# A change to a kernel

A Trainium2 kernel in Tile. Each change is traced through the code before it is run; then its result is given, and at the end why.

## The inputs

From the reference program:

~~~python
D_MODEL = 1024
BATCH = 1
SEQ = 1024
DEPTH = 2
DEC_BATCH = 8
DEC_SEQ = 1
PAST_LEN = 1024
PAGE_SIZE = 128
N_META = 16
HEAD_DIM = 64
ATT_WIDTH = D_MODEL // 2
ATT_HEADS = ATT_WIDTH // HEAD_DIM
ATT_KV_HEADS = ATT_HEADS // 4
KV_WIDTH = ATT_KV_HEADS * HEAD_DIM
WINDOW = 128
ATT_BLOCK = 128
ROPE_THETA = 10000.0
S5_WIDTH = D_MODEL // 4
S5_GROUP_CH = 16
S5_GROUPS = S5_WIDTH // S5_GROUP_CH
S5_STATE = 64
SSD_WIDTH = D_MODEL // 4
SSD_HEAD_DIM = 64
SSD_HEADS = SSD_WIDTH // SSD_HEAD_DIM
SSD_GROUPS = 2
SSD_STATE = 64
SSD_CONV = 4
SSD_CHUNK = 128
SSD_CONV_DIM = SSD_WIDTH + 2 * SSD_GROUPS * SSD_STATE
MIX_WIDTH = ATT_WIDTH + S5_WIDTH + SSD_WIDTH
N_IN = ATT_WIDTH + 2 * KV_WIDTH + S5_WIDTH + SSD_WIDTH + SSD_CONV_DIM + SSD_HEADS
FFN_HIDDEN = ((8 * D_MODEL + 3 * 256 - 1) // (3 * 256)) * 256
NORM_EPS = 1e-6
kernel_name = "hymba_swa_s5_ssd_decoder_step"
F32 = jnp.float32
_first_inputs = setup_inputs
_narrow_inputs = setup_inputs
~~~

The reference program's inputs, by name, type and shape:

~~~text
x_prompt: float32 [1, 1024, 1024]
x_sample: float32 [8, 1, 1024]
cache_k: float32 [2, 8, 128, 2, 64]
cache_v: float32 [2, 8, 128, 2, 64]
state_s5_re: float32 [2, 8, 16, 64]
state_s5_im: float32 [2, 8, 16, 64]
state_ssd_conv: float32 [2, 8, 3, 512]
state_ssd: float32 [2, 8, 4, 64, 64]
meta_tokens: float32 [16, 1024]
ln1_g: float32 [2, 1024]
w_in: float32 [2, 1024, 1796]
attn_sinks: float32 [2, 8]
attn_out_g: float32 [2, 512]
s5_a_re: float32 [2, 16, 64]
s5_a_im: float32 [2, 16, 64]
s5_log_dt: float32 [2, 16]
s5_b_re: float32 [2, 16, 64, 16]
s5_b_im: float32 [2, 16, 64, 16]
s5_c_re: float32 [2, 16, 16, 64]
s5_c_im: float32 [2, 16, 16, 64]
s5_d: float32 [2, 256]
s5_glu_w: float32 [2, 256, 256]
s5_glu_b: float32 [2, 256]
s5_out_g: float32 [2, 256]
ssd_conv_w: float32 [2, 4, 512]
ssd_conv_b: float32 [2, 512]
ssd_dt_bias: float32 [2, 4]
ssd_a_log: float32 [2, 4]
ssd_d: float32 [2, 4]
ssd_norm_g: float32 [2, 256]
w_out: float32 [2, 1024, 1024]
ln2_g: float32 [2, 1024]
w_gate: float32 [2, 1024, 2816]
w_up: float32 [2, 1024, 2816]
w_down: float32 [2, 2816, 1024]
lnf_g: float32 [1024]
~~~

## The kernel

This version passes the check below. Parts that the changes do not touch are left out, as marked.

~~~python
import math
from contextlib import ExitStack
import concourse.bass as bass
import concourse.tile as tile
from concourse import mybir
F32 = mybir.dt.float32
F32R = mybir.dt.float32r
BF16 = mybir.dt.bfloat16
AF = mybir.ActivationFunctionType
ALU = mybir.AluOpType
AX = mybir.AxisListType
PSUM = bass.MemoryType.PSUM
DRAM = bass.MemoryType.DRAM
D = 1024
NMETA = 16
SEQ = 1024
NDEC = 8
NTOK = NMETA + SEQ + NDEC
DEPTH = 2
FH = 2816
NHID = FH // 128
TH = (528, 520)
T0 = (0, 528)
NPR = (528, 512)
CH = (((0, 264), (264, 528)), ((0, 264), (264, 520)))
CHN = (((16, 272), (272, 528)), CH[1])
NK8 = (66, 64)
HGROUPS = ((0, 8), (8, 16), (16, 22))
EPS = 1e-6
MT = ["xs0", "xs1", "B", "C", "dt", "u0", "u1", "k", "v", "q0", "q1", "q2", "q3", "z0", "z1"]
def build(ctx, tc, A):
    nc = tc.nc
    V, S, G, PE = nc.vector, nc.scalar, nc.gpsimd, nc.tensor
    cst = ctx.enter_context(tc.tile_pool(name="cst", bufs=1))
    hlp = ctx.enter_context(tc.tile_pool(name="hlp", bufs=8))
    hhp = ctx.enter_context(tc.tile_pool(name="hhp", bufs=8))
    wp = ctx.enter_context(tc.tile_pool(name="wp", bufs=3))
    stp = ctx.enter_context(tc.tile_pool(name="stp", bufs=3))
    ftp = ctx.enter_context(tc.tile_pool(name="ftp", bufs=2))
    slp = ctx.enter_context(tc.tile_pool(name="slp", bufs=29))
    smp = ctx.enter_context(tc.tile_pool(name="smp", bufs=16))
    kvp = ctx.enter_context(tc.tile_pool(name="kvp", bufs=1))
    big = ctx.enter_context(tc.tile_pool(name="big", bufs=2, space=PSUM))
    mxp = ctx.enter_context(tc.tile_pool(name="mxp", bufs=6, space=PSUM))
    drp = ctx.enter_context(tc.tile_pool(name="drp", bufs=1, space=DRAM))
    uid = [0]
    def nm(s):
        uid[0] += 1
        return f"{s}_{uid[0]}"
    lend = {"from": "s", "half": None, "psum": "o"}
    PSB = {"o": 3, "a": 3}
    def slot():
        if lend["from"] == "hl":
            t = lend["half"]
            if t is not None:
                lend["half"] = None
                return t
            t = hlp.tile([128, 2, 528], F32R, tag="hl", name=nm("hs"))
            lend["half"] = t[:, 1].bitcast(F32)
            return t[:, 0].bitcast(F32)
        return slp.tile([128, 528], F32, tag="s", name=nm("s"))
    def together(*jobs):
        alive = list(jobs)
        while alive:
            for job in list(alive):
                g, lend["from"], lend["psum"] = job
                if next(g, job) is job:
                    alive.remove(job)
        lend.update({"from": "s", "half": None, "psum": "o"})
    def steps(g, n):
        for _ in range(n):
            next(g, None)
    def one_by_one(*jobs):
        for g in jobs:
            together((g, "s", "o"))
    def small():
        return smp.tile([128, 64], F32, tag="m" + lend["psum"], name=nm("m"), bufs=8)
    def pbig():
        return big.tile([128, 512], F32, tag="b", name=nm("pb"))
    def pmx():
        return mxp.tile([128, 512], F32, tag="x" + lend["psum"], name=nm("px"), bufs=PSB[lend["psum"]])
    def dram(shape, s):
        return drp.tile(shape, F32, tag=nm("d" + s), name=nm("d" + s))
    def const(shape, s, dt=F32):
        return cst.tile(shape, dt, tag=nm("c" + s), name=nm("c" + s))
    def load(out, in_):
        nc.sync.dma_start(out=out, in_=in_)
    evn = [0]
    def evac(out, in_):
        evn[0] += 1
        if evn[0] % 2:
            S.copy(out, in_)
        else:
            V.tensor_copy(out, in_)
    ident = const([128, 128], "id")
    tri = const([128, 128], "tri")
    kvsel = const([64, 128], "kvs")
    pk = const([128, A["pack"].shape[1]], "pack")
    identb = const([128, 128], "idb", BF16)
    maskb = const([128, 256], "mkb", BF16)
    ones = const([128, 128], "ones")
    V.memset(ones, 1.0)
    epst = const([128, 1], "eps")
    V.memset(epst, EPS)
    kz = const([128, 2, 656], "kz")
    hz = const([128, 2, 4, 2, 67], "hz")
    sz = const([128, 2, 8, 2, 8], "sz")
    for t in (kz, hz, sz):
        G.memset(t, 0.0)
    po = PACK_OFF
    def load_consts():
        load(ident, A["ident"])
        load(tri, A["tri"])
        load(kvsel, A["kvsel"])
        mf = slot()
        load(mf[:, 0:256], A["mask"])
        V.tensor_copy(identb, ident)
        V.tensor_copy(maskb, mf[:, 0:256])
    def par(name, l=None):
        o, n = po[name]
        if l is None:
            return pk[:, o:o + n]
        n //= DEPTH
        return pk[:, o + l * n:o + (l + 1) * n]
    x = [None, None]
    def load_x(hf):
        x[hf] = [slp.tile([128, 528], F32, tag="s", name=nm("x")) for k in range(8)]
        for c0, c1 in CH[hf]:
            for k in range(8):
                load(x[hf][k][:, c0:c1], A["xt"][k, :, T0[hf] + c0:T0[hf] + c1])
    def weights(src, nk):
        raw = wp.tile([128, 8, 128], F32, tag="wr", name=nm("wr"), bufs=2)
        with tc.high_priority(offset=3000):
            load(raw[:, 0:nk], src)
        wh = wp.tile([128, 8, 128], F32R, tag="wh", name=nm("wh"))
        S.copy(wh[:, 0:nk], raw[:, 0:nk])
        wl = wp.tile([128, 8, 128], F32R, tag="wl", name=nm("wl"))
        V.tensor_sub(wl[:, 0:nk], raw[:, 0:nk], wh[:, 0:nk].bitcast(F32))
        return wh, wl
    def split(dst, cols, src, view=None):
        h, l = dst[:, 0, cols], dst[:, 1, cols]
        if view is not None:
            h, l = view(h), view(l)
        S.copy(h, src)
        V.tensor_sub(l, src, h.bitcast(F32))
    def mm3(ps, w, acts, c0, c1):
        wh, wl = w
        n = len(acts)
        for k in range(n):
            ah, al = acts[k][:, 0, c0:c1], acts[k][:, 1, c0:c1]
            PE.matmul(ps, wh[:, k, :], ah, start=(k == 0), stop=False)
            PE.matmul(ps, wh[:, k, :], al, start=False, stop=False)
            PE.matmul(ps, wl[:, k, :], ah, start=False, stop=(k == n - 1))
    def rstd_of(tiles, c0, c1, nfeat, scale2, out=None):
        n = c1 - c0
        acc = None
        for t in tiles:
            sq = ftp.tile([128, 264], F32, tag="sq", name=nm("sq"), bufs=3)
            S.activation(sq[:, :n], t[:, c0:c1], AF.Square)
            if acc is None:
                acc = sq
            else:
                G.tensor_tensor(acc[:, :n], acc[:, :n], sq[:, :n], ALU.add)
        ps = pmx()
        PE.matmul(ps[:, :n], ones, acc[:, :n], start=True, stop=True)
        rs = ftp.tile([128, 264], F32, tag="rs", name=nm("rs")) if out is None else out
        S.activation(rs[:, :n], ps[:, :n], AF.Sqrt, bias=epst[:, 0:1], scale=scale2 / nfeat)
        V.reciprocal(rs[:, :n], rs[:, :n])
        return rs
    def norm_split(tiles, chunks, nfeat, gains, outs):
        for c0, c1 in chunks:
            n = c1 - c0
            rs = rstd_of(tiles, c0, c1, nfeat, 1.0)
            for i, t in enumerate(tiles):
                xn = ftp.tile([128, 264], F32, tag="xn", name=nm("xn"))
                V.scalar_tensor_tensor(xn[:, :n], t[:, c0:c1], gains[:, i:i + 1], rs[:, :n], ALU.mult, ALU.mult)
                split(outs[i], slice(c0, c1), xn[:, :n])
    def norm_inplace(tiles, chunks, nfeat, gains, scale2=1.0):
        for c0, c1 in chunks:
            n = c1 - c0
            rs = rstd_of(tiles, c0, c1, nfeat, scale2)
            for i, t in enumerate(tiles):
                V.scalar_tensor_tensor(t[:, c0:c1], t[:, c0:c1], gains[:, i:i + 1], rs[:, :n], ALU.mult, ALU.mult)
    def hl():
        return hlp.tile([128, 2, 528], F32R, tag="hl", name=nm("hl"))
    def hh():
        return hhp.tile([128, 2, 528], F32R, tag="hh", name=nm("hh"))
    def chunks_of(l, hf):
        return CH[hf] if l + 1 < DEPTH else CHN[hf]
    P = {}
    for l in range(DEPTH):
        for hf in range(2):
            T = TH[hf]
# ... lines 194 to 197 left out
            P[l, hf, "ud"] = dram([2, 128, NDEC], "ud")
            P[l, hf, "q"] = dram([4, 128, T], "q")
            P[l, hf, "mixa"] = dram([4, 128, T], "mixa")
            for j in range(4):
                P[l, hf, f"mix{j}"] = P[l, hf, "mixa"][j]
            for j in range(4, 8):
                P[l, hf, f"mix{j}"] = dram([128, T], "mix")
    def in_norm(l, hf, new):
        xn = [new() for _ in range(8)]
        g = par("ln1", l)
        rs = slot()
        for c0, c1 in CH[hf]:
            for k, t in enumerate(x[hf]):
                h, lo = xn[k][:, 0, c0:c1], xn[k][:, 1, c0:c1]
                S.activation(h, t[:, c0:c1], AF.Copy, scale=g[:, k:k + 1])
                V.scalar_tensor_tensor(lo, t[:, c0:c1], g[:, k:k + 1], h.bitcast(F32), ALU.mult, ALU.subtract)
            rstd_of(x[hf], c0, c1, D, 1.0, rs[:, c0:c1])
        return xn, rs
    def in_proj(l, hf, xr):
        xn, rs = xr
        T = TH[hf]
        nk = NK8[hf]
        for mi, name in enumerate(MT):
            w = weights(A["w_in"][l, mi], 8)
            st = stp.tile([128, 528], F32, tag="st", name=nm("st"))
            for c0, c1 in CH[hf]:
                n = c1 - c0
                ps = pbig()
                mm3(ps[:, :n], w, xn, c0, c1)
                if name == "dt":
                    V.tensor_mul(st[0:4, c0:c1], ps[0:4, :n], rs[0:4, c0:c1])
                elif name[0] == "u":
                    e = min(c1, NPR[hf])
                    sv = st[:, 0:8 * nk].rearrange("p (s k) -> p k s", s=8)
                    by8 = lambda t: t.rearrange("p (k s) -> p k s", s=8)
                    V.tensor_mul(sv[:, c0 // 8:e // 8, :], by8(ps[:, :e - c0]), by8(rs[:, c0:e]))
                    if e < c1:
                        V.tensor_mul(st[:, e:c1], ps[:, e - c0:n], rs[:, e:c1])
                else:
                    V.tensor_mul(st[:, c0:c1], ps[:, :n], rs[:, c0:c1])
            with tc.high_priority(offset=3000):
                if name == "dt":
                    load(P[l, hf, "dt"], st[0:4, :T])
                elif name[0] == "u":
                    load(P[l, hf, "u"][int(name[1])], st[:, :8 * nk])
                    if T > 8 * nk:
                        load(P[l, hf, "ud"][int(name[1])], st[:, 8 * nk:T])
                elif name[0] == "q":
                    load(P[l, hf, "q"][int(name[1])], st[:, :T])
                else:
                    load(P[l, hf, name], st[:, :T])
            yield
    S5 = {}
    def s5_prep(l):
# ... lines 252 to 254 left out
        def t8():
            cnt[0] += 1
            return sc[:, cnt[0] - 1, :]
        def mul(a, b, o=None):
            o = t8() if o is None else o
            V.tensor_mul(o, a, b)
            return o
        def add(a, b, o=None):
            o = t8() if o is None else o
            V.tensor_add(o, a, b)
            return o
        def sub(a, b, o=None):
            o = t8() if o is None else o
            V.tensor_sub(o, a, b)
            return o
        def ts(a, s1, s2, o0, o1, o=None):
            o = t8() if o is None else o
            V.tensor_scalar(o, a, s1, s2, o0, o1)
            return o
        def stt(a, s, b, o0, o1, o=None):
            o = t8() if o is None else o
            V.scalar_tensor_tensor(o, a, s, b, o0, o1)
            return o
        are, aim = par("are", l), par("aim", l)
        dt = t8()
        S.activation(dt, par("ldt", l), AF.Exp)
        mag = mul(dt, are)
        S.activation(mag, mag, AF.Exp)
# ... lines 283 to 287 left out
        c1 = 6.28125
# ... lines 289 to 296 left out
        def horner(cs):
            q = t8()
            V.tensor_scalar_mul(q, z, cs[-1])
            for c in cs[-2::-1]:
                V.scalar_tensor_tensor(q, q, c, z, ALU.add, ALU.mult)
            return q
# ... lines 303 to 311 left out
        pw = cst.tile([128, 2, 9, 8], F32, tag=f"pw{l}", name=f"pw{l}")
# ... lines 313 to 319 left out
        def cmul(ar, ai, br, bi, orr, oi):
            mul(ar, br, t1)
            mul(ai, bi, t2)
            sub(t1, t2, orr)
            mul(ar, bi, t1)
            mul(ai, br, t2)
            add(t1, t2, oi)
# ... lines 327 to 331 left out
        add(den, t1, den)
        V.reciprocal(den, den)
        xr = t8()
        V.tensor_scalar_add(xr, pr[1], -1.0)
# ... lines 336 to 352 left out
        def b16(t):
            return t.unsqueeze(2).to_broadcast([128, 8, 16])
# ... lines 355 to 391 left out
        r8 = cst.tile([128, 8], F32, tag=f"r8{l}", name=f"r8{l}")
# ... lines 393 to 424 left out
            def pb(e, t, n):
                return t[:, e, 0:n, p:p + 2].rearrange("p d a -> p a d").unsqueeze(2).to_broadcast([128, 2, 16, n])
            def cb_(t, n):
                return t[:, p:p + 2, :].unsqueeze(3).to_broadcast([128, 2, 16, n])
# ... lines 429 to 477 left out
    def s5(l, hf):
        tabs, tabr, dV, dW, dT, pw, r8 = S5[l]
        nk = NK8[hf]
        T = TH[hf]
# ... lines 482 to 487 left out
        if dec:
            s0 = kvp.tile([128, 2, 8, 8], F32, tag="s5st", name=nm("s5st"))
# ... lines 490 to 492 left out
            hn = kvp.tile([128, 2, 8, 8], F32, tag="s5hn", name=nm("s5hn"))
        car = kvp.tile([128, 2, 8], F32, tag=f"s5car{hf}", name=nm("s5car"))
        ys = []
        for r in range(2):
# ... lines 497 to 501 left out
            ut = kvp.tile([128, 8, 80], F32, tag="ut", name=nm("ut"))
# ... lines 503 to 514 left out
            def vmat(p, e, h):
                o = ((p % 2) * 2 + e) * 128 + 64 * h
                return vm[p // 2][:, o:o + 64]
# ... lines 518 to 525 left out
            C_, S_ = tcv[:, 0, :, 0:nk], tcv[:, 1, :, 0:nk]
# ... lines 527 to 596 left out
            if dec:
                yt2 = smp.tile([16, 8, 8], F32, tag="yd", name=nm("yd"), bufs=1)
# ... lines 599 to 625 left out
        Y = []
# ... lines 627 to 638 left out
        Z = [slot(), slot()]
# ... lines 640 to 651 left out
        norm_inplace(Z, chunks, 256, gg, scale2=1.0 / 16)
# ... lines 653 to 659 left out
    def ssd(l, hf):
        T, NP = TH[hf], NPR[hf]
# ... lines 662 to 666 left out
        if dec:
            cst8 = kvp.tile([128, 4, 8, 3], F32, tag="cst8", name=nm("cst8"))
# ... lines 669 to 709 left out
        sm5 = kvp.tile([128, 9, 20], F32, tag="ssds", name=nm("ssds"), bufs=2)
# ... lines 711 to 725 left out
        S.activation(e_, e_, AF.Exp, scale=-1.0)
# ... lines 727 to 764 left out
        for c0, nq, bi in blocks:
# ... lines 766 to 789 left out
            E = slot()
# ... lines 791 to 808 left out
            for t in range(2):
                py = pmx()
                for r in range(2):
                    o_ = py[64 * r:64 * r + 64, 0:nq]
                    PE.matmul(o_, xd_[0:nq, (2 * t + r) * 64:(2 * t + r) * 64 + 64],
                              E[0:nq, (2 * t + r) * nq:(2 * t + r + 1) * nq], start=True, stop=(hT is None))
                    if hT is not None:
                        PE.matmul(o_, hT[:, r, :], cz4[:, t, r, :], start=False, stop=True)
                V.scalar_tensor_tensor(yt[t][:, cols], X[t][:, cols], par("ssdd", l)[:, t:t + 1], py[:, 0:nq],
                                       ALU.mult, ALU.add)
            pst = pmx()
            for g in range(2):
                PE.matmul(pst[64 * g:64 * g + 64, 0:128], btok[:, 64 * g:64 * g + 64],
                          xd_[0:nq, 256 + 128 * g:256 + 128 * g + 128], start=True, stop=True)
            hN = kvp.tile([128, 2, 64], F32, tag="hT", name=nm("hT"), bufs=3)
            if hT is None:
                V.tensor_copy(hN.rearrange("p r d -> p (r d)"), pst[:, 0:128])
            else:
# ... lines 827 to 836 left out
        for t in range(2):
            zi, th = slot(), slot()
            load(zi[:, :T], P[l, hf, f"z{t}"])
            S.activation(th[:, :T], zi[:, :T], AF.Tanh, scale=0.5)
            V.scalar_tensor_tensor(zi[:, :T], th[:, :T], 1.0, zi[:, :T], ALU.add, ALU.mult)
            V.scalar_tensor_tensor(yt[t][:, :T], zi[:, :T], 0.5, yt[t][:, :T], ALU.mult, ALU.mult)
        norm_inplace(yt, CH[hf], 256, par("ssdg", l))
        for t in range(2):
            load(P[l, hf, f"mix{6 + t}"], yt[t][:, :T])
    def ssd_dec(l, X, Bt, Ct, dt, dA, yt):
        NP = NPR[1]
        pb = pmx()
        PE.transpose(pb[0:8, 0:128], Bt[:, NP:NP + 8], ident)
        PE.transpose(pb[0:8, 128:256], Ct[:, NP:NP + 8], ident)
        bc = smp.tile([8, 256], F32, tag="bc", name=nm("bc"), bufs=1)
        V.tensor_copy(bc, pb[0:8, 0:256])
        db = dram([8, 256], "bc")
        load(db, bc)
        dd = small()
        q = dd[0:8, 0:64].rearrange("p (a h t b) -> p a h t b", a=2, h=2, t=2)
        for a, src in ((0, dt), (1, dA)):
            for h in range(2):
                V.tensor_mul(q[:, a, h], src[0:8, 16:20].rearrange("p (t h) -> p h t", h=2)[:, h].unsqueeze(2)
                             .to_broadcast([8, 2, 8]), ident[0:8, 0:8].unsqueeze(1).to_broadcast([8, 2, 8]))
        pq = pmx()
        for h in range(2):
            for a in range(2):
                PE.matmul(pq[64 * h:64 * h + 64, 16 * a:16 * a + 16], ones[0:8, 0:64],
                          dd[0:8, (a * 2 + h) * 16:(a * 2 + h) * 16 + 16], start=True, stop=True)
        dx = small()
        S.activation(dx[:, 16:32], pq[:, 16:32], AF.Exp)
        for t in range(2):
            V.tensor_mul(dx[:, 8 * t:8 * t + 8], pq[:, 8 * t:8 * t + 8], X[t][:, NP:NP + 8])
        for t in range(2):
# ... lines 871 to 874 left out
            load(hs[:, 0:512], A["ssdst"][l, t])
            load(b3, db[:, 64 * t:64 * t + 64].unsqueeze(0).to_broadcast([128, 8, 64]))
            load(c3, db[:, 128 + 64 * t:128 + 64 * t + 64].unsqueeze(0).to_broadcast([128, 8, 64]))
            V.tensor_mul(h3, h3, dx[:, 16 + 8 * t:24 + 8 * t].unsqueeze(2).to_broadcast([128, 8, 64]))
            V.tensor_mul(b3, b3, dx[:, 8 * t:8 * t + 8].unsqueeze(2).to_broadcast([128, 8, 64]))
            V.tensor_add(h3, h3, b3)
            load(A["o_ssds"][l, t], hs[:, 0:512])
            V.tensor_mul(c3, c3, h3)
            ysum = small()
            V.tensor_reduce(ysum[:, 0:8], c3, axis=AX.X, op=ALU.add)
            V.scalar_tensor_tensor(yt[t][:, NP:NP + 8], X[t][:, NP:NP + 8], par("ssdd", l)[:, t:t + 1], ysum[:, 0:8],
                                   ALU.mult, ALU.add)
    kvprev = {}
    def rows32(dst, src, cols):
        for a in range(2):
            for s in range(2):
                d0, s0 = a * 64 + s * 32, a * 64 + (1 - s) * 32
                yield d0, s0
    def attn(l, hf):
        T, NP = TH[hf], NPR[hf]
# ... lines 895 to 918 left out
        for i in range(4):
            PE.transpose(pvt[:, 128 * i:128 * i + 128], vt[:, f0 + 128 * i:f0 + 128 * i + 128], ident)
        evac(vtok[:, 0:512], pvt)
        if hf == 0:
            vmeta = kvp.tile([16, 128], F32, tag="vmeta", name=nm("vmeta"))
            pvm = pmx()
            PE.transpose(pvm[0:16, 0:128], vt[:, 0:16], ident)
            V.tensor_copy(vmeta, pvm[0:16, 0:128])
            kp = kvp.tile([128, 256], F32, tag="kvprev", name=nm("kvprev"))
            for lo, hi, h in halves:
                G.tensor_copy(kp[lo:hi, 0:128], kz[lo:hi, h, 400:528])
            G.tensor_copy(kp[:, 128:256], vtok[:, 384:512])
            kvprev[l] = kp
        else:
            kn = small()
            for lo, hi, h in halves:
                load(A["o_kp"][l, lo:hi], kz[lo:hi, h, 128 + 384:128 + 512])
                G.tensor_copy(kn[lo:hi, 0:8], kz[lo:hi, h, 640:648])
            load(A["o_vp"][l], vt[:, 384:512])
            load(A["o_kn"][l], kn[:, 0:8])
            load(A["o_vn"][l], vt[:, 512:520])
        nsk = small()
        V.tensor_scalar_mul(nsk[:, 0:8], par("sink", l), -1.0)
        ss = kvp.tile([128, 528], F32, tag="rsa", name=nm("rsa"), bufs=2)
        def finish(o_, c0, n):
            ov = o_[:, 0:4 * n].rearrange("p (j t) -> p j t", j=4)
            load(P[l, hf, "mixa"][:, :, c0:c0 + n].rearrange("j p t -> p j t"), ov)
            sq = slot()
            S.activation(sq[:, 0:4 * n], o_[:, 0:4 * n], AF.Square)
            G.tensor_tensor(sq[:, 0:2 * n], sq[:, 0:2 * n], sq[:, 2 * n:4 * n], ALU.add)
            G.tensor_tensor(sq[:, 0:n], sq[:, 0:n], sq[:, n:2 * n], ALU.add)
            pss = pmx()
            PE.matmul(pss[:, 0:n], ones, sq[:, 0:n], start=True, stop=True)
            S.copy(ss[:, c0:c0 + n], pss[:, 0:n])
        def rope(c0, nq):
            qa, qb = slot(), slot()
            qav = qa[:, 0:4 * nq].rearrange("p (j t) -> p j t", j=4)
            qbv = qb[:, 0:4 * nq].rearrange("p (j t) -> p j t", j=4)
            load(qav, pq[:, :, c0:c0 + nq].rearrange("j p t -> p j t"))
            for d0, s0 in rows32(qb, pq, None):
                load(qbv[d0:d0 + 32], pq[:, s0:s0 + 32, c0:c0 + nq].rearrange("j p t -> p j t"))
            cb = cos[:, c0:c0 + nq].unsqueeze(1).to_broadcast([128, 4, nq])
            sb = sin[:, c0:c0 + nq].unsqueeze(1).to_broadcast([128, 4, nq])
            G.tensor_tensor(qav, qav, cb, ALU.mult)
            G.tensor_tensor(qbv, qbv, sb, ALU.mult)
            V.tensor_add(qav, qav, qbv)
            return qav
        def geometry(c0, nq, bi):
            if hf == 0 and c0 == 0:
                return 0, 0, 16, 128
            if hf == 0 and bi == 0:
                return 16, 0, 144, 112
            return 128, c0 - 128 + off, 256, 0
        nskv = nsk[:, 0:8].rearrange("p (v j) -> p j v", v=2)
        def scores(blk, qav, jp):
            c0, nq, bi = blk
            nb, k0, nkk, m0 = geometry(*blk)
            sm = small()
            mxx, nmx, den, es, rc = [sm[0:nq, 4 * i:4 * i + 4] for i in range(5)]
            v22 = lambda t: t.rearrange("p (j v) -> p j v", j=2)
            sk = nskv[0:nq, 2 * jp:2 * jp + 2, :]
            pss, ps_ = [], []
            for j2 in range(2):
                ps = pmx()
                psv = ps[0:nq, 0:2 * nkk].rearrange("p (h k) -> p h k", h=2)
                PE.matmul(psv, identb[0:nq, 0:nq], maskb[0:nq, m0:m0 + nkk].unsqueeze(1).to_broadcast([nq, 2, nkk]),
                          start=True, stop=False)
                PE.matmul(psv, qav[:, 2 * jp + j2, :], kz[:, :, k0:k0 + nkk], start=False, stop=True)
                V.tensor_reduce(mxx[:, 2 * j2:2 * j2 + 2], psv, axis=AX.X, op=ALU.max)
                pss.append(psv)
            V.scalar_tensor_tensor(v22(nmx), v22(mxx), -0.125, sk, ALU.mult, ALU.min)
            V.tensor_sub(v22(es), v22(nmx), sk)
            for j2 in range(2):
                p_ = slot()
                pv = p_[0:nq, 0:2 * nkk].rearrange("p (h k) -> p h k", h=2)
                for h in range(2):
                    j = 2 * j2 + h
                    S.activation(pv[:, h, :], pss[j2][:, h, :], AF.Exp, bias=nmx[:, j:j + 1], scale=0.125,
                                 accum_out=den[:, j:j + 1])
                ps_.append(pv)
            S.activation(es, es, AF.Exp)
            V.tensor_add(den, den, es)
            V.reciprocal(rc, den)
            for j in range(4):
                V.tensor_scalar_mul(ps_[j // 2][:, j % 2, :], ps_[j // 2][:, j % 2, :], rc[:, j:j + 1])
            return ps_
        def values(blk, ps_, jp, po_):
            c0, nq, bi = blk
            nb, k0, nkk, m0 = geometry(*blk)
            ptp = pmx() if nb else None
            ptc = pmx()
            for j2 in range(2):
                for kv in range(2):
                    o = (2 * kv + j2) * nq
                    pv = ps_[j2][:, kv, :]
                    if nb:
                        PE.transpose(ptp[0:nb, o:o + nq], pv[:, 0:nb], ident[0:nq, 0:nq])
                    PE.transpose(ptc[0:nq, o:o + nq], pv[:, nb:nb + nq], ident[0:nq, 0:nq])
            pc = slot()
            S.copy(pc[0:nq, 0:4 * nq], ptc[0:nq, 0:4 * nq])
            if nb:
                pp = slot()
                S.copy(pp[0:nb, 0:4 * nq], ptp[0:nb, 0:4 * nq])
            for kv in range(2):
                lo, hi = 64 * kv, 64 * kv + 64
                oo = po_[lo:hi, 2 * jp * nq:(2 * jp + 2) * nq]
                cs_ = slice(2 * kv * nq, (2 * kv + 2) * nq)
                if nb:
                    if nb == 16:
                        vpre = vmeta[:, lo:hi]
                    elif bi > 0:
                        vpre = vtok[:, (bi - 1) * 128 + lo:(bi - 1) * 128 + hi]
                    else:
                        vpre = kvprev[l][:, 128 + lo:128 + hi]
                    PE.matmul(oo, vpre, pp[0:nb, cs_], start=True, stop=False)
                vcur = vmeta[:, lo:hi] if nb == 0 else vtok[:, bi * 128 + lo:bi * 128 + hi]
                PE.matmul(oo, vcur, pc[0:nq, cs_], start=not nb, stop=True)
            if jp == 1:
                o_ = slot()
                evac(o_[:, 0:4 * nq], po_[:, 0:4 * nq])
                finish(o_, c0, nq)
# ... lines 1040 to 1046 left out
        for blk in blocks:
            qav = rope(blk[0], blk[1])
            po_ = None
            for jp in range(2):
                ps_ = scores(blk, qav, jp)
                if todo:
                    values(*todo.pop(0))
                if po_ is None:
                    po_ = pmx()
                todo.append((blk, ps_, jp, po_))
                yield
        while todo:
            values(*todo.pop(0))
        c0 = chunks_of(l, hf)[0][0]
        S.activation(ss[:, c0:T], ss[:, c0:T], AF.Sqrt, bias=epst[:, 0:1], scale=1.0 / 512)
        V.reciprocal(ss[:, c0:T], ss[:, c0:T])
        rs_att[l, hf] = ss
    def attn_dec(l, cos, sin, kn, vt, oT):
        NP = 512
        pq = P[l, 1, "q"]
        qd = smp.tile([128, 2, 4, 8], F32, tag="qd", name=nm("qd"), bufs=1)
        load(qd[:, 0], pq[:, :, NP:NP + 8].rearrange("j p t -> p j t"))
        for d0, s0 in rows32(qd, pq, None):
            load(qd[d0:d0 + 32, 1], pq[:, s0:s0 + 32, NP:NP + 8].rearrange("j p t -> p j t"))
        V.tensor_mul(qd[:, 0], qd[:, 0], cos[:, NP:NP + 8].unsqueeze(1).to_broadcast([128, 4, 8]))
        V.tensor_mul(qd[:, 1], qd[:, 1], sin[:, NP:NP + 8].unsqueeze(1).to_broadcast([128, 4, 8]))
        V.tensor_add(qd[:, 0], qd[:, 0], qd[:, 1])
        qz = small()
        V.memset(qz, 0.0)
        qzv = qz.rearrange("p (b v r) -> p b v r", b=8, v=2)
        for kv in range(2):
            lo, hi = 64 * kv, 64 * kv + 64
            V.tensor_copy(qzv[lo:hi, :, kv, :], qd[lo:hi, 0].rearrange("p r b -> p b r"))
        ps = pmx()
        for hb in range(2):
            kc = slot()
            load(kc[:, 0:512].rearrange("p (b k) -> p b k", b=4), A["ckt"][l, :, 4 * hb:4 * hb + 4, :])
            for b in range(4):
                PE.matmul(ps[:, (4 * hb + b) * 8:(4 * hb + b) * 8 + 8], kc[:, b * 128:b * 128 + 128],
                          qz[:, (4 * hb + b) * 8:(4 * hb + b) * 8 + 8], start=True, stop=True)
        st_ = small()
        V.tensor_copy(st_, ps[:, 0:64])
        pr_ = small()
        V.tensor_mul(pr_.rearrange("p (b x) -> p b x", b=8), qz.rearrange("p (b x) -> p b x", b=8),
                     kn.unsqueeze(2).to_broadcast([128, 8, 8]))
        p2 = pmx()
        PE.transpose(p2[0:64, 0:128], st_, ident)
        PE.matmul(p2[0:64, 128:129], pr_, ones[:, 0:1], start=True, stop=True)
        sm = small()
        mxx, nmx, den, es, rc, nsk = [sm[0:64, i:i + 1] for i in range(6)]
        V.tensor_scalar_mul(nsk, par("sinkd", l)[0:64], -1.0)
        V.tensor_reduce(mxx, p2[0:64, 0:129], axis=AX.X, op=ALU.max)
        V.scalar_tensor_tensor(nmx, mxx, -0.125, nsk, ALU.mult, ALU.min)
        pt = slot()
        S.activation(pt[0:64, 0:129], p2[0:64, 0:129], AF.Exp, bias=nmx, scale=0.125, accum_out=den)
        V.tensor_sub(es, nmx, nsk)
        S.activation(es, es, AF.Exp)
        V.tensor_add(den, den, es)
        V.reciprocal(rc, den)
        V.tensor_scalar_mul(pt[0:64, 0:129], pt[0:64, 0:129], rc)
        p3 = pmx()
        PE.transpose(p3[:, 0:64], pt[0:64, 0:128], ident[0:64, 0:64])
        pT = small()
        V.tensor_copy(pT, p3[:, 0:64])
        dg = small()
        V.tensor_scalar_mul(dg[0:64, :], ident[0:64, 0:64], pt[0:64, 128:129])
        p4 = pmx()
        PE.matmul(p4[:, 0:64], kvsel, dg[0:64, :], start=True, stop=True)
        p5 = pmx()
        for hb in range(2):
            vc = slot()
            load(vc[:, 0:512].rearrange("p (b k) -> p b k", b=4), A["cv"][l, 4 * hb:4 * hb + 4].rearrange("b k d -> k b d"))
            for b in range(4):
                PE.matmul(p5[:, (4 * hb + b) * 8:(4 * hb + b) * 8 + 8], vc[:, b * 128:b * 128 + 128],
                          pT[:, (4 * hb + b) * 8:(4 * hb + b) * 8 + 8], start=True, stop=True)
        on = small()
        onv = on.rearrange("p (b v r) -> p b v r", b=8, v=2)
        vn = vt[:, 512:520].unsqueeze(2).to_broadcast([128, 8, 8])
        V.tensor_mul(on.rearrange("p (b x) -> p b x", b=8), p4[:, 0:64].rearrange("p (b x) -> p b x", b=8), vn)
        p5v = p5[:, 0:64].rearrange("p (b v r) -> p b v r", b=8, v=2)
        for kv in range(2):
            lo, hi = 64 * kv, 64 * kv + 64
            V.tensor_add(oT[lo:hi].rearrange("p r b -> p b r"), p5v[lo:hi, :, kv, :], onv[lo:hi, :, kv, :])
    rs_att = {}
    def mixers(l, hf):
        one_by_one(ssd(l, hf), s5(l, hf))
        together((attn(l, hf), "s", "a"))
        return rs_att[l, hf]
    def out_proj(l, hf, rs):
        ch = chunks_of(l, hf)
        a, T = ch[0][0], TH[hf]
        mix = []
        for j in (4, 5, 6, 7, 0, 1, 2, 3):
            st = stp.tile([128, 528], F32, tag="st", name=nm("mo"))
            load(st[:, a:T], P[l, hf, f"mix{j}"][:, a:T])
            if j < 4:
                V.scalar_tensor_tensor(st[:, a:T], st[:, a:T], par("attg", l)[:, j:j + 1], rs[:, a:T], ALU.mult, ALU.mult)
            m = hl()
            split(m, slice(a, T), st[:, a:T])
            mix.append(m)
        for m in range(8):
            w = weights(A["w_out"][l, m], 8)
            for c0, c1 in ch:
                n = c1 - c0
                ps = pbig()
                mm3(ps[:, :n], w, mix, c0, c1)
                V.tensor_add(x[hf][m][:, c0:c1], x[hf][m][:, c0:c1], ps[:, :n])
    def ffn_norm(l, hf):
        xn = [hl() for _ in range(8)]
        norm_split(x[hf], chunks_of(l, hf), D, par("ln2", l), xn)
        return xn
    def ffn_up(l, hf, xn, grp):
        hs = []
        for i in range(*grp):
            wg = weights(A["w_gate"][l, i], 8)
            wu = weights(A["w_up"][l, i], 8)
            ht = hh()
            for c0, c1 in chunks_of(l, hf):
                n = c1 - c0
                pg, pu = pbig(), pbig()
                mm3(pg[:, :n], wg, xn, c0, c1)
                mm3(pu[:, :n], wu, xn, c0, c1)
                th = ftp.tile([128, 264], F32, tag="th", name=nm("th"))
                S.activation(th[:, :n], pg[:, :n], AF.Tanh, scale=0.5)
                V.scalar_tensor_tensor(th[:, :n], th[:, :n], 1.0, pg[:, :n], ALU.add, ALU.mult)
                V.scalar_tensor_tensor(th[:, :n], th[:, :n], 0.5, pu[:, :n], ALU.mult, ALU.mult)
                split(ht, slice(c0, c1), th[:, :n])
            hs.append(ht)
        return hs
    def ffn_down(l, hf, hs, grp):
        g0, g1 = grp
        for m in range(8):
            w = weights(A["w_down"][l, m, :, g0:g1, :], g1 - g0)
            for c0, c1 in chunks_of(l, hf):
                n = c1 - c0
                ps = pbig()
                mm3(ps[:, :n], w, hs, c0, c1)
                V.tensor_add(x[hf][m][:, c0:c1], x[hf][m][:, c0:c1], ps[:, :n])
    def ffn(l, hf, xn, between=None):
        for grp in HGROUPS:
            hs = ffn_up(l, hf, xn, grp)
            if between is not None and grp is HGROUPS[-1]:
                between()
            ffn_down(l, hf, hs, grp)
    def final(hf):
        for c0, c1 in CHN[hf]:
            n = c1 - c0
            rs = rstd_of(x[hf], c0, c1, D, 1.0)
            for i in range(8):
                V.scalar_tensor_tensor(x[hf][i][:, c0:c1], x[hf][i][:, c0:c1], par("lnf")[:, i:i + 1], rs[:, :n],
                                       ALU.mult, ALU.mult)
                load(A["o_y"][i, :, T0[hf] + c0:T0[hf] + c1], x[hf][i][:, c0:c1])
    load_x(0)
    load(pk, A["pack"])
    na = in_norm(0, 0, hl)
    load_consts()
    ip, prep = in_proj(0, 0, na), s5_prep(0)
    steps(ip, 2)
    load_x(1)
    steps(prep, 3)
    steps(ip, 3)
    sd = ssd(0, 0)
    steps(prep, 3)
    steps(ip, 3)
    nb = in_norm(0, 1, hh)
    steps(prep, 9)
    steps(ip, 9)
    together((s5(0, 0), "s", "o"),(attn(0, 0), "hl", "a"), (sd,"s","o"))
    ra = rs_att[0, 0]
    one_by_one(in_proj(0, 1, nb))
    load_x(0)
    out_proj(0, 0, ra)
    na = ffn_norm(0, 0)
    rb = mixers(0, 1)
    one_by_one(s5_prep(1))
    ffn(0, 0, na)
    load_x(1)
    out_proj(0, 1, rb)
    na = in_norm(1, 0, hh)
    one_by_one(in_proj(1, 0, na))
    nb = ffn_norm(0, 1)
    ra = mixers(1, 0)
    ffn(0, 1, nb)
    nb = in_norm(1, 1, hh)
    out_proj(1, 0, ra)
    one_by_one(in_proj(1, 1, nb))
    na = ffn_norm(1, 0)
    rb = mixers(1, 1)
    for l in range(DEPTH):
        load(A["o_ko"][l], A["ck"][l, :, 1:128, :])
        load(A["o_vo"][l], A["cv"][l, :, 1:128, :])
    late = []
    def between():
        out_proj(1, 1, rb)
        late.append(ffn_norm(1, 1))
    ffn(1, 0, na, between)
    final(0)
    ffn(1, 1, late[0])
    final(1)
PACK = [("ln1", 16), ("ln2", 16), ("lnf", 8), ("attg", 8), ("s5og", 4), ("ssdg", 4), ("glub", 4), ("s5d8", 32),
        ("cw", 32), ("cb", 8), ("dtb", 8), ("alog", 8), ("ssdd", 4), ("sink", 16), ("sinkd", 2),
        ("are", 16), ("aim", 16), ("ldt", 16)]
PACK_OFF = {}
_o = 0
for _n, _w in PACK:
    PACK_OFF[_n] = (_o, _w)
    _o += _w
NPACK = _o
_OUTS = {
# ... lines 1256 to 1262 left out
def _host(i):
# ... lines 1264 to 1278 left out
    def tiles(w, nm_):
        L, K_, M_ = w.shape
        return c(w.reshape(L, K_ // 128, 128, M_ // 128, 128).transpose(0, 3, 2, 1, 4))
# ... lines 1282 to 1288 left out
    P = {}
    def feat(a, n):
        return a.reshape(a.shape[0], n, 128).transpose(2, 0, 1)
    P["ln1"] = feat(i["ln1_g"], 8)
    P["ln2"] = feat(i["ln2_g"], 8)
    P["lnf"] = i["lnf_g"].reshape(8, 128).T
    P["attg"] = feat(i["attn_out_g"][:, hp], 4)
    P["s5og"] = feat(i["s5_out_g"], 2)
    P["ssdg"] = feat(i["ssd_norm_g"], 2)
# ... lines 1298 to 1307 left out
    sd = np.tile(i["attn_sinks"], (1, 16)).T
    P["sinkd"] = sd
    def gn(a):
        a = a.reshape((2, 8, 2, 64) + a.shape[3:])
        a = np.moveaxis(a, (2, 3), (0, 1))
        return a.reshape((128, 2, 8) + a.shape[4:])
# ... lines 1314 to 1318 left out
    r["s5bc"] = c(np.stack(bc, axis=2).transpose(1, 0, 2, 3, 4).reshape(2, 128, 512))
    r["pack"] = c(np.concatenate([np.reshape(P[n], (128, w)) for n, w in PACK], axis=1).astype(f))
    st = np.stack([i["state_s5_re"], i["state_s5_im"]], axis=1)
    st = st.reshape(2, 2, 8, 8, 2, 64).transpose(0, 4, 5, 1, 3, 2)
    r["s5st"] = c(st.reshape(2, 128, 2, 8, 8))
    r["cstate"] = c(i["state_ssd_conv"].reshape(2, 8, 3, 4, 128).transpose(0, 4, 3, 1, 2))
    ss = i["state_ssd"].reshape(2, 8, 2, 2, 64, 64).transpose(0, 2, 3, 4, 1, 5)
    r["ssdst"] = c(ss.reshape(2, 2, 128, 512))
    ck = i["cache_k"].reshape(2, 8, 128, 128)
    r["ck"] = c(ck)
    r["cv"] = c(i["cache_v"].reshape(2, 8, 128, 128))
    r["ckt"] = c(ck.transpose(0, 3, 1, 2))
    r["ident"] = np.eye(128, dtype=f)
    t = np.arange(128)
    r["tri"] = (t[:, None] <= t[None, :]).astype(f)
# ... lines 1334 to 1344 left out
def kernel(**inputs):
# ... lines 1346 to 1351 left out
    A = {}
    for name, a in arrays.items():
        A[name] = nc.dram_tensor(name, a.shape, mybir.dt.from_np(a.dtype), kind="ExternalInput").ap()
    for name, shape in _OUTS.items():
        A[name] = nc.dram_tensor(name, shape, F32, kind="ExternalOutput").ap()
    with tile.TileContext(nc, schedule_with_timeline_sim=True) as tc:
        with ExitStack() as ctx:
            build(ctx, tc, A)
    o = _run(nc, [arrays], core_ids=[0]).results[0]
# ... lines 1361 to 1364 left out
    def kvp_(a):
        return c(a.transpose(0, 2, 1).reshape(2, 1, 128, 2, 64))
    def kvs(old, new):
        new = new.transpose(0, 2, 1)[:, :, None, :]
        return np.concatenate([old, new], axis=2).reshape(2, 8, 128, 2, 64)
    def s5p(a):
        return c(a.reshape(2, 2, 64, 8).transpose(0, 3, 1, 2).reshape(2, 1, 16, 64))
    def s5s(a):
        return c(a.reshape(2, 2, 64, 8, 8).transpose(0, 4, 3, 1, 2).reshape(2, 8, 16, 64))
# ... lines 1374 to 1384 left out
~~~

## The check

Each version is built for the chip and then run in the instruction-level simulator with its race detector on. The run must end, and the outputs must be finite and agree with the reference within bounds. A version can fail by a data race, a semaphore race, a deadlock, NaN or inf, wrong values, a read of memory that it has not written, or a refusal by the build. The simulator fills memory that was never written with NaN and refuses most reads of bytes that still belong to an earlier tile. Tile gives a tile its slot at its first write; tiles of one tag take their slots in the order in which the code first writes them, while other ready work may be reordered; a deadlock over slots is found when the kernel is built. The race detector takes semaphore waits and drains, with what follows from them, as order. Queue order serves between TensorE's matmuls and transposes, except in the row-tile case below; on another engine it does not order a compute instruction's write after an earlier compute instruction's read, whatever the distance. It also counts as data races, when nothing orders them, two engines on one PSUM bank and 32-partition quadrant, reads included; two matmuls from different row tiles of one tiling mode into one bank and quadrant; and two Pool instructions in which different Q7 cores both read or both write the same 16 partitions, the cores being counted from each operand's start partition. A wait on an engine's compute instruction covers its earlier compute instructions. Most reads of SBUF or PSUM bytes last written under another tensor's name are refused, padding included.

## Change 1, to the kernel above

~~~diff
--- before.py
+++ after.py
@@ -161,12 +161,24 @@
                 acc = sq
             else:
                 G.tensor_tensor(acc[:, :n], acc[:, :n], sq[:, :n], ALU.add)
+        rs = ftp.tile([128, 264], F32, tag="rs", name=nm("rs")) if out is None else out
+        S.copy(rs[:, :n], rstd_rows(acc, n, scale2 / nfeat))
+        return rs
+    def rstd_rows(acc, n, scale):
+        nb = -(-n // 128)
+        w = n // nb
         ps = pmx()
-        PE.matmul(ps[:, :n], ones, acc[:, :n], start=True, stop=True)
-        rs = ftp.tile([128, 264], F32, tag="rs", name=nm("rs")) if out is None else out
-        S.activation(rs[:, :n], ps[:, :n], AF.Sqrt, bias=epst[:, 0:1], scale=scale2 / nfeat)
-        V.reciprocal(rs[:, :n], rs[:, :n])
-        return rs
+        for j in range(nb):
+            PE.matmul(ps[0:w, j:j + 1], acc[:, j * w:j * w + w], ones[:, 0:1], start=True, stop=True)
+        sm = small()[0:w, 0:nb]
+        S.activation(sm, ps[0:w, 0:nb], AF.Sqrt, bias=epst[0:w, 0:1], scale=scale)
+        V.reciprocal(sm, sm)
+        dg = ftp.tile([128, 264], F32, tag="dg", name=nm("dg"))
+        V.tensor_mul(dg[0:w, :n].rearrange("p (j q) -> p j q", j=nb), ident[0:w, 0:w].unsqueeze(1).to_broadcast([w, nb, w]),
+                     sm.unsqueeze(2).to_broadcast([w, nb, w]))
+        p2 = pmx()
+        PE.matmul(p2[:, :n], ones[0:w, :], dg[0:w, :n], start=True, stop=True)
+        return p2[:, :n]
     def norm_split(tiles, chunks, nfeat, gains, outs):
         for c0, c1 in chunks:
             n = c1 - c0
@@ -939,17 +951,16 @@
             load(A["o_vn"][l], vt[:, 512:520])
         nsk = small()
         V.tensor_scalar_mul(nsk[:, 0:8], par("sink", l), -1.0)
-        ss = kvp.tile([128, 528], F32, tag="rsa", name=nm("rsa"), bufs=2)
         def finish(o_, c0, n):
             ov = o_[:, 0:4 * n].rearrange("p (j t) -> p j t", j=4)
-            load(P[l, hf, "mixa"][:, :, c0:c0 + n].rearrange("j p t -> p j t"), ov)
             sq = slot()
             S.activation(sq[:, 0:4 * n], o_[:, 0:4 * n], AF.Square)
             G.tensor_tensor(sq[:, 0:2 * n], sq[:, 0:2 * n], sq[:, 2 * n:4 * n], ALU.add)
             G.tensor_tensor(sq[:, 0:n], sq[:, 0:n], sq[:, n:2 * n], ALU.add)
-            pss = pmx()
-            PE.matmul(pss[:, 0:n], ones, sq[:, 0:n], start=True, stop=True)
-            S.copy(ss[:, c0:c0 + n], pss[:, 0:n])
+            rs = rstd_rows(sq, n, 1.0 / 512)
+            for j in range(4):
+                V.scalar_tensor_tensor(ov[:, j], ov[:, j], par("attg", l)[:, j:j + 1], rs, ALU.mult, ALU.mult)
+            load(P[l, hf, "mixa"][:, :, c0:c0 + n].rearrange("j p t -> p j t"), ov)
         def rope(c0, nq):
             qa, qb = slot(), slot()
             qav = qa[:, 0:4 * nq].rearrange("p (j t) -> p j t", j=4)
@@ -1057,10 +1068,6 @@
                 yield
         while todo:
             values(*todo.pop(0))
-        c0 = chunks_of(l, hf)[0][0]
-        S.activation(ss[:, c0:T], ss[:, c0:T], AF.Sqrt, bias=epst[:, 0:1], scale=1.0 / 512)
-        V.reciprocal(ss[:, c0:T], ss[:, c0:T])
-        rs_att[l, hf] = ss
     def attn_dec(l, cos, sin, kn, vt, oT):
         NP = 512
         pq = P[l, 1, "q"]
@@ -1127,20 +1134,16 @@
         for kv in range(2):
             lo, hi = 64 * kv, 64 * kv + 64
             V.tensor_add(oT[lo:hi].rearrange("p r b -> p b r"), p5v[lo:hi, :, kv, :], onv[lo:hi, :, kv, :])
-    rs_att = {}
     def mixers(l, hf):
         one_by_one(ssd(l, hf), s5(l, hf))
         together((attn(l, hf), "s", "a"))
-        return rs_att[l, hf]
-    def out_proj(l, hf, rs):
+    def out_proj(l, hf):
         ch = chunks_of(l, hf)
         a, T = ch[0][0], TH[hf]
         mix = []
         for j in (4, 5, 6, 7, 0, 1, 2, 3):
             st = stp.tile([128, 528], F32, tag="st", name=nm("mo"))
             load(st[:, a:T], P[l, hf, f"mix{j}"][:, a:T])
-            if j < 4:
-                V.scalar_tensor_tensor(st[:, a:T], st[:, a:T], par("attg", l)[:, j:j + 1], rs[:, a:T], ALU.mult, ALU.mult)
             m = hl()
             split(m, slice(a, T), st[:, a:T])
             mix.append(m)
@@ -1196,8 +1199,8 @@
                 V.scalar_tensor_tensor(x[hf][i][:, c0:c1], x[hf][i][:, c0:c1], par("lnf")[:, i:i + 1], rs[:, :n],
                                        ALU.mult, ALU.mult)
                 load(A["o_y"][i, :, T0[hf] + c0:T0[hf] + c1], x[hf][i][:, c0:c1])
+    load(pk, A["pack"])
     load_x(0)
-    load(pk, A["pack"])
     na = in_norm(0, 0, hl)
     load_consts()
     ip, prep = in_proj(0, 0, na), s5_prep(0)
@@ -1212,32 +1215,31 @@
     steps(prep, 9)
     steps(ip, 9)
     together((s5(0, 0), "s", "o"),(attn(0, 0), "hl", "a"), (sd,"s","o"))
-    ra = rs_att[0, 0]
     one_by_one(in_proj(0, 1, nb))
     load_x(0)
-    out_proj(0, 0, ra)
+    out_proj(0, 0)
     na = ffn_norm(0, 0)
-    rb = mixers(0, 1)
+    mixers(0, 1)
     one_by_one(s5_prep(1))
     ffn(0, 0, na)
     load_x(1)
-    out_proj(0, 1, rb)
+    out_proj(0, 1)
     na = in_norm(1, 0, hh)
     one_by_one(in_proj(1, 0, na))
     nb = ffn_norm(0, 1)
-    ra = mixers(1, 0)
+    mixers(1, 0)
     ffn(0, 1, nb)
     nb = in_norm(1, 1, hh)
-    out_proj(1, 0, ra)
+    out_proj(1, 0)
     one_by_one(in_proj(1, 1, nb))
     na = ffn_norm(1, 0)
-    rb = mixers(1, 1)
+    mixers(1, 1)
     for l in range(DEPTH):
         load(A["o_ko"][l], A["ck"][l, :, 1:128, :])
         load(A["o_vo"][l], A["cv"][l, :, 1:128, :])
     late = []
     def between():
-        out_proj(1, 1, rb)
+        out_proj(1, 1)
         late.append(ffn_norm(1, 1))
     ffn(1, 0, na, between)
     final(0)
~~~

### Trace

1. Hunks in order.
- `rstd_of`: the ones-matmul, Sqrt and reciprocal move into the new `rstd_rows`. It uses two `pmx()` tiles, one `small()`, a new `ftp` tag "dg" of [128, 264] f32, and a new read of `ident`. `S.copy` moves the result from PSUM to `rs`.
- `attn`: `ss` (tag "rsa") is removed. `finish` calls `rstd_rows(sq, n, 1/512)`, scales `ov` in place by `attg` and `rs`, and then stores to "mixa".
- End of `attn`: the Sqrt and reciprocal on `ss` are removed, and so is `rs_att`.
- `mixers`, `out_proj`: the `rs` argument and the `j < 4` scaling are removed.
- Main sequence: `load(pk, ...)` moves ahead of `load_x(0)`, and the `ra`/`rb` arguments go. The lines `na = in_norm(0, 0, hl)` and `load_consts()` keep their order.

2. Shapes in `rstd_rows`. Does `nb * w` equal `n` for every caller?
- n = 264 (chunks (0,264) and (264,528)): nb = 3, w = 88, 3·88 = 264.
- n = 256 (chunks (264,520), (16,272), (272,528)): nb = 2, w = 128.
- n = 128 and n = 16 (attention blocks): nb = 1, w = n. An 8-column decode call would also give nb = 1.
Every split is exact, so the `rearrange` with `j=nb` divides evenly.

3. Arithmetic for n = 264.
- Trip j = 0: lhsT is `acc[:, 0:88]`, rhs is `ones[:, 0:1]`, and `ps[0:88, 0]` receives the column sums of tokens 0..87.
- Trip j = 1 covers tokens 88..175 into column 1. Trip j = 2 covers tokens 176..263 into column 2.
- Each matmul has `start=True, stop=True`. The Trainium skill, page "PSUM — Partial Sum Buffer", states that the first-matmul flag clears the written-bits of the bank and not its data, so columns 0 and 1 keep their sums when column 2 is written.
- `dg[p, j, q] = ident[p, q] * sm[p, j]`. Then `p2[m, j*88+q] = sum over p of dg[p, j, q] = sm[q, j]`, the rstd of token j·88+q, on all 128 partitions.
The value equals the old one, provided `ident` holds the identity when it is read.

4. Who writes `ident` before this new read? The only writer is `load(ident, A["ident"])` inside `load_consts`. The main sequence after the change reads:
`load(pk, A["pack"])`, `load_x(0)`, `na = in_norm(0, 0, hl)`, `load_consts()`.
`in_norm` runs, for the first chunk (0, 264), `rstd_of(x[hf], c0, c1, D, 1.0, rs[:, c0:c1])`. That calls `rstd_rows(acc, 264, 1/1024)`, which emits
`V.tensor_mul(dg[0:w, :n]..., ident[0:w, 0:w].unsqueeze(1)..., sm...)` with w = 88.
`in_norm` is a plain function with no `yield`, so both of its chunks are traced in full before `load_consts()` is called. `ident = const([128, 128], "id")` only declares the tile. The memsets at the top cover `ones`, `epst`, `kz`, `hz` and `sz`, not `ident`.
In the passing version `rstd_of` read only `ones` and `epst`, both memset before `in_norm`, which is why `load_consts()` could come later. After the change, `ident[0:88, 0:88]` is read twice (once per chunk) in program order ahead of its first write.

5. Can scheduling rescue it? Tile derives dependencies from the order in which the code touches a tile. A read traced before the write has no read-after-write edge to that write. The later DMA is instead a write after a read, so it is placed behind the two `tensor_mul` reads. No wait makes the multiply see the loaded identity. `ident` is the only tile of its tag and has no earlier contents. A tile also gets its slot at its first write, and at this read no write has happened. The read is of bytes never written under that name, on every schedule.
If the read were let through, the NaN fill would pass into `dg`, `p2`, `rs`, and through `V.tensor_mul(st[...], ps[...], rs[...])` into every `in_proj(0, 0)` output. The unwritten read comes first in that chain.

6. Operand legality.
- `V.tensor_mul` on `dg`: two SBUF inputs, `ident[0:w]` and `sm` = `small()[0:w, 0:nb]`, both starting at partition 0, so the same quadrant.
- `S.activation` reads PSUM `ps[0:w, 0:nb]` with bias `epst[0:w, 0:1]`, and all w rows were written by the matmuls.
- The second matmul has K = w on both operands from partition 0 and N ≤ 264 ≤ 512.
- `V.scalar_tensor_tensor(ov[:, j], ov[:, j], attg, rs, ...)` has one PSUM tensor input, `rs`. The same PSUM page allows VectorE one such input, and this instruction stays at that count.
- No GpSimd instruction or DMA touches PSUM.

7. PSUM slots, tag "xa" with 3 buffers, inside `finish`. Writes come in this order for a block: `ptp`, `ptc`, the matmuls into `po_`, the evac of `po_`, then `ps` and `p2` of `rstd_rows`. The loop traces `scores(blk, qav, jp)` of the next block before `values(*todo.pop(0))`, and those two score tiles are released by their Exp activations, which depend on nothing later. The next block's `po_` is declared after that `values` call and first written one trip later. At `finish`, the old `po_` is released by the evac, `ps` by the Sqrt, and `p2` by the four scalings. At most two of the three slots are needed at once there, so no cycle forms. Lines 1040 to 1046, with the decode call, are left out.

8. PSUM tag "xo" in `rstd_of`: `ps` is released after the Sqrt and `p2` after `S.copy`. Neither release waits on a later tile of the tag. The callers in `s5` and `ssd` are partly left out. The printed `norm_inplace` call in `ssd` follows the block loop.

9. `small()` slots, 8 per tag. In `attn`, `nsk` and `kn` are long-lived, and the new `sm` is released after the `dg` multiply. That leaves room.

10. Space. Tag "dg" adds 264·4 = 1056 bytes × 2 buffers = 2112 bytes per partition. Tag "rsa" frees 528·4 × 2 = 4224 bytes. The net is 2112 bytes less. PSUM tags and buffer counts are unchanged.

11. Moved scaling. `ov[:, j]` is column block j of `o_`, stored to `mixa[j]`, which is `mix{j}`. The old `out_proj` multiplied `mix{j}` by `attg[:, j]` and `rs` for j < 4, so the factor per element is the same. The Square reads `o_` before the in-place scaling in program order, and the store is traced after it. No printed line uses the tile `ss` any more. Moving `load(pk, ...)` earlier keeps it ahead of `par("ln1", l)`.

12. Weighing. Shapes, arithmetic, slots and space close. One fault is certain on every schedule and sits in the first norm of the kernel: `in_norm(0, 0, hl)` reads `ident` before `load_consts()` writes it. The forecast is a failure by a read of memory never written. NaN downstream, or a build objection to a tile read before its first write, are the less likely forms of the same fault.

Verdict before the run: it reads memory that it has not written, or goes out of bounds (chance of passing: 4 in 100).

### Result

The version read memory that it had not written, or went out of bounds.

~~~text
RuntimeError: Attempt to read data for sbuf tensor cid_2_90 (id: 6) accessed memory that's uninitialized
~~~

## Trying a fix

Step 4 found it. The message's `cid_2` is `ident`: `const` calls `nm("cid")` twice, for tag and name, giving 1 and 2. A repair must put `load_consts()` ahead of the first `in_norm`; that covers every norm and every table that function fills.

~~~diff
--- before.py
+++ after.py
@@ -1202,6 +1202,6 @@
     load(pk, A["pack"])
     load_x(0)
+    load_consts()
     na = in_norm(0, 0, hl)
-    load_consts()
     ip, prep = in_proj(0, 0, na), s5_prep(0)
     steps(ip, 2)
~~~

The DMA into `ident` is now traced before both `dg` multiplies, so Tile makes them wait for it. The mask's `slot()` becomes the ninth tile of tag "s", beside eight of `x`, out of 29, and is released by one copy. No space is added. The remaining risk is a fault hidden so far: slots of tags "xo" and "mo" where `s5` and `ssd` are partly left out, or the decode call of `finish`. The printed orders close, so a pass is likely. Chance of passing: 86 in 100.

The patched version passed the check.

The run confirms that with `load_consts()` first the whole changed kernel passes, decode call included; it was not run on a chip. The patch cures the fault: the `dg` multiplies now wait for the load of `ident`, which the data needs. It keeps all of the change and only traces the loads of `tri`, `kvsel` and the mask, with two copies, earlier than needed. The "must" in the try was too strict: the fault asks only that `ident` be written before the first `in_norm`. Moving `load(ident, A["ident"])` alone would be the narrower patch, untested here.

## Why change 1 failed

The rule comes from the code and the message: a tile must be written earlier in program order than its first read, and the simulator refuses most reads of unwritten bytes, this `tensor_mul`'s included. Before the change the same call order was safe because `rstd_of` read only `ones` and `epst` among the constants, both memset before `in_norm`. A chip would be harmed too (not run): the multiply would take stale SBUF bytes, and `rs` scales every output of `in_proj(0, 0, na)`.

The trace in hindsight. Step 4 decided it. The failing run settles the doubt of step 12: the build accepted the kernel, and the simulator stopped at the unwritten read, before any NaN was reported. Steps 7 and 8 rested partly on left-out lines, the decode call in `attn` and the callers in `s5` and `ssd`. The patched version passed with those lines in it, so their conclusion that no slot deadlock forms holds. Its outputs agreed with the reference within bounds, which bears out the values of steps 3 and 11 too.

To carry over. When a change adds a read of a constant tile to a shared helper, find the helper's earliest call in the main sequence and check that the line which loads that constant stands before it.
